# A change to a kernel

A Trainium2 kernel in raw Bass for eight cores. Each change is traced through the code before it is run; then its result is given, and at the end why.

## The inputs

From the reference program:

~~~python
D_MODEL = 1024
BATCH = 8
SEQ = 2048
DEPTH = 1
DEC_BATCH = 128
DEC_SEQ = 4
HG_HEADS = 4
HG_DK = 128
HG_DV = 128
HG_WIDTH = HG_HEADS * HG_DK
GDN_HEADS = 4
GDN_DK = 128
GDN_DV = 128
GDN_QK = GDN_HEADS * GDN_DK
GDN_V = GDN_HEADS * GDN_DV
CONV_W = 4
CONV_CH = 2 * GDN_QK + GDN_V
MEM_LEN = 256
MEM_HEADS = 4
MEM_HD = 128
MEM_WIDTH = MEM_HEADS * MEM_HD
N_BRANCH = 3
FF_RAW = -(-8 * D_MODEL // 3)
FFN_HIDDEN = -(-FF_RAW // 256) * 256
IN_WIDTH = 4 * HG_WIDTH + CONV_CH + GDN_V + 2 * GDN_HEADS + MEM_WIDTH + N_BRANCH * D_MODEL
CHUNK = 64
EPS = 1e-6
F32 = jnp.float32
def setup_inputs(seed: int = 0) -> dict:
    key = jax.random.key(seed)
    ks = iter(jax.random.split(key, 32))
    def nrm(shape, scale):
        return jax.random.normal(next(ks), shape, F32) * scale
    def gain(shape):
        return 1.0 + nrm(shape, 0.05)
    a_log = jnp.log(jax.random.uniform(next(ks), (DEPTH, GDN_HEADS), F32, 1.0, 16.0))
    dtv = jnp.exp(jax.random.uniform(next(ks), (DEPTH, GDN_HEADS), F32,
                                     math.log(1e-3), math.log(1e-1)))
    dt_bias = dtv + jnp.log(-jnp.expm1(-dtv))
    return {
        "x_prompt": nrm((BATCH, SEQ, D_MODEL), 1.0),
        "x_sample": nrm((DEC_BATCH, DEC_SEQ, D_MODEL), 1.0),
        "mem_prompt": nrm((BATCH, MEM_LEN, D_MODEL), 1.0),
        "cache_mem_k": nrm((DEPTH, DEC_BATCH, MEM_LEN, MEM_HEADS, MEM_HD), 1.0),
        "cache_mem_v": nrm((DEPTH, DEC_BATCH, MEM_LEN, MEM_HEADS, MEM_HD), 1.0),
        "state_hgrn": nrm((DEPTH, DEC_BATCH, HG_HEADS, HG_DK, HG_DV), 0.5),
        "state_gdn": nrm((DEPTH, DEC_BATCH, GDN_HEADS, GDN_DK, GDN_DV), 0.1),
        "state_gdn_conv": nrm((DEPTH, DEC_BATCH, CONV_W - 1, CONV_CH), 1.0),
        "hg_lb_logits": nrm((DEPTH + 1, HG_WIDTH), 0.5),
        "g_pre_mix": gain((DEPTH, D_MODEL)),
        "w_in": nrm((DEPTH, D_MODEL, IN_WIDTH), D_MODEL ** -0.5),
        "w_conv": nrm((DEPTH, CONV_W, CONV_CH), 0.5),
        "a_log": a_log,
        "dt_bias": dt_bias,
        "g_hg_out": gain((DEPTH, HG_WIDTH)),
        "g_gdn_out": gain((DEPTH, GDN_DV)),
        "g_mem": gain((DEPTH, D_MODEL)),
        "w_mem_kv": nrm((DEPTH, D_MODEL, 2 * MEM_WIDTH), D_MODEL ** -0.5),
        "w_br_hg": nrm((DEPTH, HG_WIDTH, D_MODEL), HG_WIDTH ** -0.5),
        "w_br_gdn": nrm((DEPTH, GDN_V, D_MODEL), GDN_V ** -0.5),
        "w_br_mem": nrm((DEPTH, MEM_WIDTH, D_MODEL), MEM_WIDTH ** -0.5),
        "w_out": nrm((DEPTH, D_MODEL, D_MODEL), D_MODEL ** -0.5),
        "g_post_mix": gain((DEPTH, D_MODEL)),
        "g_pre_ffn": gain((DEPTH, D_MODEL)),
        "w_ffn_in": nrm((DEPTH, D_MODEL, 2 * FFN_HIDDEN), D_MODEL ** -0.5),
        "w_ffn_out": nrm((DEPTH, FFN_HIDDEN, D_MODEL), FFN_HIDDEN ** -0.5),
        "g_post_ffn": gain((DEPTH, D_MODEL)),
    }
~~~

## The kernel

This version passes the check below. Parts that the changes do not touch are left out, as marked.

~~~python
import numpy as np
import ml_dtypes
import concourse.bass as bass
import concourse.mybir as mybir
from concourse.ap import AP
from concourse.bass_utils import run_bass_kernel_spmd
F32 = mybir.dt.float32
BF16 = mybir.dt.bfloat16
AF = mybir.ActivationFunctionType
ALU = mybir.AluOpType
NCORES = 8
D = 1024
# ... lines 13 to 15 left out
NTOK = SEQ + NS * TS
MEM = 256
# ... lines 18 to 21 left out
SB_TOP = 229344
class Sig:
# ... lines 24 to 29 left out
    def up(self, *key):
        self.n += self.step
        if self.filled:
            assert self.count[key] == self.n, (self.sem, key)
        else:
            assert key not in self.count, (self.sem, key)
            self.count[key] = self.n
        return self.sem, self.step
    def at(self, key):
        return self.count[key] if self.filled else 0
# ... lines 40 to 42 left out
    def then_inc(self, sem, step):
        return self
COUNTING = Counting()
class Eng:
# ... lines 47 to 52 left out
    def wait_ge(self, sig, *key):
        if sig is None:
            return
        value = sig.at(key)
        if self.h is None or value <= self.seen.get(id(sig), 0):
            return
        self.flush()
        self.last = (sig.sem, value)
        self.seen[id(sig)] = value
# ... lines 62 to 70 left out
    def dma(self, out, in_):
        if self.h is None:
            return COUNTING
        self.flush()
        return self.h.dma_start(out=out, in_=in_)
# ... lines 76 to 79 left out
    def tr(self, out, in_, ident):
# ... lines 81 to 83 left out
    def act(self, out, in_, func, **kw):
        if self.h is None:
            return COUNTING
        return self.go(self.h.activation(out=out, in_=in_, func=func, **kw))
# ... lines 88 to 91 left out
    def ts(self, out, in0, s1, s2, op0, op1=None):
        if self.h is None:
            return COUNTING
        if op1 is None:
            return self.go(self.h.tensor_scalar(out=out, in0=in0, scalar1=s1, scalar2=None, op0=op0))
        return self.go(self.h.tensor_scalar(out=out, in0=in0, scalar1=s1, scalar2=s2, op0=op0, op1=op1))
# ... lines 98 to 105 left out
    def memset(self, out, val):
        if self.h is None:
            return COUNTING
        return self.go(self.h.memset(out, val))
# ... lines 110 to 118 left out
    before = e.turn.get(bank, (None,))
    e.turn[bank] = (sig,) + key
    return before
class Place:
    def __init__(self, nc):
        self.nc = nc
        self.off = SB_BASE
        self.n = 0
    def at(self, name, shape, dtype, off):
        per = 2 if dtype == BF16 else 4
        for x in shape[1:]:
            per *= x
        assert off % 32 == 0 and off >= SB_BASE and off + per <= SB_TOP, (name, off, per)
        self.n += 1
        self.off = (off + per + 31) // 32 * 32
        return self.nc.alloc_sbuf_tensor_at("%s_%d" % (name, self.n), list(shape), dtype, offset=off)
    def new(self, name, shape, dtype):
        return self.at(name, shape, dtype, self.off)
# ... lines 137 to 203 left out
def build_program():
    nc = bass.Bass("TRN2", target_bir_lowering=False)
    A = Place(nc)
# ... lines 207 to 212 left out
    mem_prompt = din("mem_prompt", [MEM, D])
# ... lines 214 to 219 left out
    g_pre_mix = din("g_pre_mix", [D])
    w_hg = din("w_in_hgrn", [128, 8, 2048])
    w_gd = din("w_in_gdn", [128, 8, 2056])
    w_mq = din("w_in_mem", [128, 8, 512])
    w_gate = din("w_in_gates", [8, 128, 8, 3, 128])
# ... lines 225 to 229 left out
    g_mem = din("g_mem", [D])
    w_mem_kv = din("w_mem_kv", [128, 8, 1024])
    w_br_hg = din("w_br_hg", [128, 4, D])
    w_br_gdn = din("w_br_gdn", [128, 4, D])
    w_br_mem = din("w_br_mem", [128, 4, D])
# ... lines 235 to 242 left out
    lmask_d = din("lmasks", [128, 1024], BF16)
# ... lines 244 to 263 left out
    lmk = A.new("lmk", [128, 8, 128], BF16)
# ... lines 265 to 268 left out
    def C(name, rows=128):
        o, w = CONST_OFFS[name]
        return cst[0:rows, o:o + w]
    VROWS = [
        ("g_pre_mix", g_pre_mix.rearrange("(k p) -> k p", p=128), 8),
        ("g_mem", g_mem.rearrange("(k p) -> k p", p=128), 8),
# ... lines 275 to 290 left out
    assert col <= 128
    for i, name in enumerate(("lb", "oml", "tmp4", "halfoml", "fbias", "noml")):
        VC[name] = 128 + 4 * i
    def vc(name, k=0, n=1):
        c0 = VC[name] + k
        return vec[:, c0:c0 + n]
    k_cst = sig("consts_loaded", 16)
    k_lmk = sig("level_masks_loaded", 16)
    k_vrow = sig("vector_rows_loaded", 16)
# ... lines 300 to 312 stand in the diff
        e.wait_ge(*turn(e, 7, k_dve, "vec"))
        e.tr(PS[7][:, 0:128], vrow[:, :], C("ident")).then_inc(*k_pe.up("vec"))
    def act_consts(e):
        e.wait_ge(k_dve, "t4")
        e.act(vc("tmp4", 0, 4), vc("tmp4", 0, 4), AF.Exp).then_inc(*k_act.up("t4"))
    def dve_consts(e):
        e.memset(vrow[:, :], 0.0).then_inc(*k_dve.up("vrow0"))
        e.wait_ge(k_cst, "cst")
        e.copy(ident_bf[:, :], C("ident")).then_inc(*k_dve.up("ident"))
# ... lines 322 to 327 stand in the diff
        e.ts(vc("tmp4", 0, 4), vc("tmp4", 0, 4), 1.0, None, ALU.add).then_inc(*k_dve.up("t4p"))
        e.wait_ge(k_dve, "t4p")
        e.recip(vc("lb", 0, 4), vc("tmp4", 0, 4)).then_inc(*k_dve.up("lb"))
        e.wait_ge(k_dve, "lb")
        e.ts(vc("oml", 0, 4), vc("lb", 0, 4), -1.0, 1.0, ALU.mult, ALU.add).then_inc(*k_dve.up("oml"))
        e.wait_ge(k_dve, "oml")
        e.ts(vc("halfoml", 0, 4), vc("oml", 0, 4), 0.5, None, ALU.mult).then_inc(*k_dve.up("halfoml"))
        e.wait_ge(k_dve, "halfoml")
        e.tt(vc("fbias", 0, 4), vc("lb", 0, 4), vc("halfoml", 0, 4), ALU.add).then_inc(*k_dve.up("fbias"))
        e.ts(vc("noml", 0, 4), vc("halfoml", 0, 4), -1.0, None, ALU.mult).then_inc(*k_dve.up("vecs"))
    OFF_XNT = A.off
    OFF_OHG = OFF_XNT + 33792
    OFF_OGDN = OFF_OHG + 16896
    OFF_OMEM = OFF_OGDN + 16896
    OFF_MRG = OFF_OMEM + 16896
    OFF_MRG_END = OFF_MRG + 33792
    xnT = A.at("xnT", [128, 8, NTOK], BF16, OFF_XNT)
    ogdnT = A.at("ogdnT", [128, 4, NTOK], BF16, OFF_OHG)
    ohgT = A.at("ohgT", [128, 4, NTOK], BF16, OFF_OGDN)
    omemT = A.at("omemT", [128, 4, NTOK], BF16, OFF_OMEM)
    mrgT = A.at("mrgT", [128, 8, NTOK], BF16, OFF_MRG)
    def x_rows(ti):
# ... lines 350 to 352 left out
    def rows_of(ti):
        return 128 if ti < 16 else 64
    wa_ld = [sig("weights_a_k%d" % k, 16) for k in range(8)]
    wb_ld = [sig("weights_b_k%d" % k, 16) for k in range(8)]
    n_ld = [sig("norm_rows%d" % i, 16) for i in range(3)]
    n_pe = sig("norm_pe")
    n_act = sig("norm_act")
    n_dve = sig("norm_dve")
    class Norm:
        def __init__(self, tag, rows, ntiles, gname, dst, off):
            A.off = off
            self.tag, self.rows, self.ntiles, self.gname, self.dst = tag, rows, ntiles, gname, dst
            self.xb = [A.new("xt%d" % i, [128, D], F32) for i in range(3)]
            self.xs = [A.new("xs%d" % i, [128, D], BF16) for i in range(3)]
            self.junk = [A.new("junk%d" % i, [128, D], BF16) for i in range(3)]
            self.stat = A.new("stat", [128, 96], F32)
    def sp_norm(e, N):
# ... lines 370 to 376 stand in the diff
            rows = rows_of(ti)
            st = lambda c: N.stat[0:rows, c + ti:c + ti + 1]
            xt = N.xb[ti % 3]
            e.wait_ge(n_dve, N.tag, "stat0")
            e.wait_ge(n_ld[ti % 3], N.tag, ti)
            if ti >= 3:
                e.wait_ge(n_act, N.tag, "sq", ti - 3)
            e.act(N.junk[ti % 3][0:rows, :], xt[0:rows, :], AF.Square, accum_out=st(0)).then_inc(*n_act.up(N.tag, "sq", ti))
            yield
            e.wait_ge(n_act, N.tag, "sq", ti)
# ... lines 387 to 397 stand in the diff
        for ti in range(N.ntiles):
# ... lines 399 to 417 stand in the diff
    wqkv = A.new("wqkv", [128, 8, 1536], BF16)
    off_wz = A.off
    wz = A.new("wz", [128, 8, 520], BF16)
    OFF_WHG = A.off
    dgw = A.new("gdgw", [128, 48, 128], BF16)
    cext = A.new("gcext", [128, 12, 3 + WG], BF16)
    cact = A.new("gcact", [128, 8, WG], F32)
    gth = [A.new("gth%d" % i, [128, 2, WG], BF16) for i in range(2)]
    gsqb = A.new("gsq", [128, 8, WG], BF16)
# ... lines 427 to 432 stand in the diff
    PTb = [[A.new("gPT%d_%d" % (i, c), [128, 4, 128], BF16) for c in range(2)] for i in range(2)]
    Vb = [A.new("gVb%d" % c, [128, 4, 128], BF16) for c in range(2)]
    assert A.off - off_lev >= 16384
    off_lnv = A.off
    glnv = A.new("glnv", [128, 4, WG], F32)
    off_qn = A.off
# ... lines 439 to 453 left out
    off_NT = A.off
    NT = [[A.new("gNT%d_%d" % (i, c), [128, 4, 128], BF16) for c in range(2)] for i in range(2)]
    off_kbg = A.off
# ... lines 457 to 460 left out
    PTF = [A.new("gPTF%d" % c, [128, 4, 128], BF16) for c in range(2)]
# ... lines 462 to 473 left out
    whg = A.at("whg", [128, 8, 2048], BF16, OFF_WHG)
    cvs = A.at("gcvs", [128, 12, 64], F32, off_lnv)
    gS0q = [A.at("gS0_%d" % q, [128, 4, 4, 128], F32, off_wqkv + 8192 * q if q < 3 else off_wz) for q in range(4)]
    gS0bf = [A.at("gS0bf%d" % q, [128, 4, 4, 128], BF16, off_lev + 4096 * q) for q in range(4)]
    cmask = A.at("gcmask", [128, 16, 64], F32, off_qn)
    nwm = [A.at("gnwm%d" % i, [128, 4, 4, 64], BF16, off_NT + 2048 * i) for i in range(2)]
    vnm = [A.at("gvnm%d" % i, [64, 4, 4, 128], BF16, (off_lnv, off_kbg)[i]) for i in range(2)]
# ... lines 481 to 521 left out
    def pe_gdn(e):
# ... lines 523 to 529 left out
        def st_b(j):
            (tok0, W, TT, cs, is_s) = GW[j]
            e.wait_ge(n_dve, "x", "dst", 16)
# ... lines 533 to 541 left out
        def st_g(j):
# ... lines 543 to 546 left out
            for c in cs:
                ts = slice(c * TT, (c + 1) * TT)
# ... lines 549 to 565 left out
        def st_a(j):
            (tok0, W, TT, cs, is_s) = GW[j]
            def pair(p):
                ps = bank(g_act, "cx", j, p)
                for cc in range(2):
                    for k in range(8):
                        e.wait_ge(wa_ld[k], "gdn")
# ... lines 573 to 591 left out
            e.wait_ge(n_dve, "x", "dst", 16)
# ... lines 593 to 647 left out
        def st_l(j):
# ... lines 649 to 651 left out
            N = NT[j % 2]
# ... lines 653 to 776 left out
    def act_gdn(e):
# ... lines 778 to 882 left out
        def st_l(j):
# ... lines 884 to 886 left out
            for k in range(1, K):
                nxt = k % 2
                yield
                for c in cs:
# ... lines 891 to 894 left out
                    if k < K - 1:
                        dst = PTb[nxt][c]
                    else:
                        dst = PTF[c]
# ... lines 899 to 952 left out
    def dve_gdn(e):
# ... lines 954 to 1002 left out
        def st_a(j):
            (tok0, W, TT, cs, is_s) = GW[j]
            def act_in(p):
                dst = cact[:, 2 * p:2 * p + 2, 0:W] if p < 4 else vTb[:, 2 * p - 8:2 * p - 6, 0:W]
# ... lines 1007 to 1013 left out
                e.stt(dst, gth[p % 2][:, :, 0:W], 1.0, two(PS[gbk["cact", j, p]], W), ALU.add, ALU.mult).then_inc(*g_dve.up("cact", j, p))
# ... lines 1015 to 1092 left out
        def st_l(j):
# ... lines 1094 to 1096 left out
            e.wait_ge(k_lmk, "lmk")
# ... lines 1098 to 1113 left out
        def st_r(j):
# ... lines 1115 to 1120 left out
            if not is_s:
                for c in cs:
# ... lines 1123 to 1129 left out
                    else:
                        e.wait_ge(g_dve, "zs", j, 1)
                        e.ts(zsg[:, :, 0:W], zsg[:, :, 0:W], gghalf[:, 0:1], None, ALU.mult).then_inc(*g_dve.up("zsg", j))
# ... lines 1133 to 1141 left out
            else:
# ... lines 1143 to 1145 left out
                e.ts(zsg[:, :, 0:W], zsg[:, :, 0:W], gghalf[:, 0:1], None, ALU.mult).then_inc(*g_dve.up("zsg", j))
# ... lines 1147 to 1185 left out
        e.wait_ge(n_dve, "x", "dst", 16)
# ... lines 1187 to 1189 left out
        e.ts(gghalf[:, :], vc("g_gdn", 0, 1), 0.5, None, ALU.mult)
        e.memset(gS32[:, :, :], 0.0)
        e.memset(gSbf[:, :, :], 0.0).then_inc(*g_dve.up("S00"))
        e.wait_ge(g_act, "nA")
        e.ts(gnA[:, :], gnA[:, :], -1.0, None, ALU.mult).then_inc(*g_dve.up("nA"))
# ... lines 1195 to 1205 stand in the diff
            negm = C("negB_s", 64) if is_s else C("negG_p")
            nsm = C("nmaskBs_s", 64) if is_s else C("nmaskGs_p")
            negb = AP(negm.tensor, negm.offset, [list(negm.ap[0]), [0, 4], list(negm.ap[1])])
            nsb = AP(nsm.tensor, nsm.offset, [list(nsm.ap[0]), [0, 4], list(nsm.ap[1])])
            for c in cs:
                e.wait_ge(g_dve, "D1a", j, c)
                e.tt(D1[c][0:TT, :, 0:TT], D1[c][0:TT, :, 0:TT], negb, ALU.add).then_inc(*g_pool.up("D1", j, c))
            for k in range(3 * j, min(3 * j + 3, 22)):
                e.dma(w_ffn_in_h[k], w_ffn_in[k]).then_inc(*c_in.up(k))
                e.dma(w_ffn_out_h[k], w_ffn_out[128 * k:128 * k + 128, :]).then_inc(*c_out.up(k))
# ... lines 1216 to 1221 left out
        def st_p(j):
            (tok0, W, TT, cs, is_s) = GW[j]
            N = NT[j % 2]
            for c in cs:
                idb = AP(ident_bf, 0, [[128, TT], [0, 4], [1, TT]])
                e.wait_ge(g_dve, "NT", j, c)
                e.tt(N[c][0:TT, :, 0:TT], N[c][0:TT, :, 0:TT], idb, ALU.add).then_inc(*g_pool.up("NTI", j, c))
# ... lines 1229 to 1239 left out
        def st_l(j):
            if GW[j][4]:
                e.wait_ge(g_pe, "qs", 8, 1, 1)
                e.wait_ge(g_dve, "kn", 8)
                for k in range(8):
                    e.dma(whg[:, k, :], w_hg[:, k, :]).then_inc(*wb_ld[k].up("hgrn"))
# ... lines 1246 to 1249 left out
    def sp_gdn(e):
        e.wait_ge(g_act, "cvo", 7, 5)
        e.dma(o_conv_p, cvp[:, :, :]).then_inc(*g_cvo[0].up(7))
        e.wait_ge(g_act, "cvo", 8, 5)
        e.dma(o_conv_s, cvs[:, :, :]).then_inc(*g_cvo[1].up(8))
        e.wait_ge(g_pe, "ktr", 8)
        e.wait_ge(g_pe, "qk", 8, 0)
        e.dma(cmask[:, :, :], cmask_d).then_inc(*g_cm.up("cm"))
        for q in range(4):
            e.wait_ge(g_pe, "z", 8 if q == 3 else 7, 1)
            e.wait_ge(g_pe, "c", 8, 5)
            e.dma(gS0q[q][:, :, :, :], st_gdn_in[q]).then_inc(*g_s0[q].up(q))
        for q in range(4):
            e.wait_ge(g_dve, "S0u", 4 * q + 3)
            e.dma(o_gdn_s[q], gS0q[q][:, :, :, :]).then_inc(*g_s0o.up(q))
        e.wait_ge(g_dve, "S", 7, 1)
        e.dma(o_gdn_p, gS32[:, :, :]).then_inc(*g_so.up("S"))
    WH = 256
    A.off = OFF_OMEM
# ... lines 1269 to 1274 left out
    A.off = OFF_WHG_END
# ... lines 1276 to 1305 left out
        for n, (sti, ti) in enumerate(HTL):
# ... lines 1307 to 1426 left out
    def act_hgrn(e):
# ... lines 1428 to 1431 left out
        def stage_a(sti):
# ... lines 1433 to 1436 left out
            for ti in range(ntile):
                e.wait_ge(h_pe, "v", sti, ti)
                e.act(v_sb[0:TT, ti, :], bank()[0:TT, :], AF.Copy).then_inc(*h_act.up("v", sti, ti))
# ... lines 1440 to 1442 left out
            for h in range(4):
                e.wait_ge(h_pe, "f", sti, h)
                e.act(thf[:, h, 0:W], bank()[:, 0:W], AF.Tanh, scale=0.5).then_inc(*h_act.up("thf", sti, h))
            for h in range(4):
                e.wait_ge(h_pe, "g", sti, h)
                e.act(thg[:, h, 0:W], bank()[:, 0:W], AF.Tanh, scale=0.5).then_inc(*h_act.up("thg", sti, h))
            yield
            yield
            for h in range(4):
                e.wait_ge(h_dve, "kk", sti, h)
                e.act(thf[:, h, 0:W], thf[:, h, 0:W], AF.Ln, scale=vc("halfoml", h), bias=vc("fbias", h)).then_inc(*h_act.up("logf", sti, h))
            yield
            yield
            for h in range(4):
                e.wait_ge(h_dve, "G", sti, h)
                e.act(eG[:, h, 0:W], hG[:, h, 0:W], AF.Exp).then_inc(*h_act.up("eG", sti, h))
                e.act(thf[:, h, 0:W], hG[:, h, 0:W], AF.Exp, scale=-1.0).then_inc(*h_act.up("eNG", sti, h))
# ... lines 1460 to 1463 left out
        def stage_b1(n):
# ... lines 1465 to 1468 left out
            e.act(hktok_2[n % 2][0:TT, :, :], PSB[4][0:TT, 0:512].rearrange("p (h d) -> p h d", h=4), AF.Copy).then_inc(*h_act.up("ktok", n))
            yield
            yield
        def stage_b2(n):
            sti, ti = HTL[n]
            (tok0, W, ntile, TT, is_s) = HSTS[sti]
            if not is_s:
                for b in range(2):
                    e.wait_ge(h_dve, "Sm", n, b)
                    e.act(hSbf[:, :, :], hS32[:, :, :], AF.Copy).then_inc(*h_act.up("Sbf", n, b))
                    yield
                e.wait_ge(h_pe, "o", n)
            else:
                for grp in range(4):
# ... lines 1483 to 1485 left out
                    e.act(hS0bf[:, :, :, :], hS0[:, :, :, :], AF.Copy).then_inc(*h_act.up("S0bf", grp))
# ... lines 1487 to 1491 left out
            if n > 0:
                e.wait_ge(h_act, "rstd", n - 1)
            e.act(hlnv[:, 0:nn], PS[2][:, 0:nn], AF.Ln, scale=1.0 / 128, bias=EPS).then_inc(*h_act.up("ln", n))
# ... lines 1495 to 1497 left out
            e.act(hrstd[:, 0:nn], hlnv[:, 0:nn], AF.Exp, scale=-0.5).then_inc(*h_act.up("rstd", n))
# ... lines 1499 to 1501 left out
    def dve_hgrn(e):
# ... lines 1503 to 1506 left out
        def stage_a(sti):
# ... lines 1508 to 1515 left out
            for h in range(4):
# ... lines 1517 to 1519 left out
                e.ts(thg[:, h, 0:W], thg[:, h, 0:W], hghalf[:, h:h + 1], None, ALU.mult).then_inc(*h_dve.up("sg", sti, h))
            yield
            for h in range(4):
                e.wait_ge(h_act, "thf", sti, h)
                e.ts(hkk[:, h, 0:W], thf[:, h, 0:W], vc("noml", h), vc("halfoml", h), ALU.mult, ALU.add).then_inc(*h_dve.up("kk", sti, h))
# ... lines 1525 to 1546 left out
        def stage_b2(n):
# ... lines 1548 to 1584 left out
            e.wait_ge(h_act, "rstd", n)
# ... lines 1586 to 1592 left out
        e.ts(hghalf[:, :], vc("g_hg", 0, 4), 0.5, None, ALU.mult).then_inc(*h_dve.up("ghalf"))
# ... lines 1594 to 1608 left out
    def sp_hgrn(e):
        gdn_done(e)
        for grp in range(4):
            i0 = 4 * grp
            if grp > 0:
                e.wait_ge(h_s0o, grp - 1)
            e.dma(hS0[:, :, :, :], st_hg_in[grp]).then_inc(*h_s0.up(grp))
            e.wait_ge(h_dve, "S0u", grp, 3)
            e.dma(o_hg_s[grp], hS0[:, :, :, :]).then_inc(*h_s0o.up(grp))
# ... lines 1618 to 1632 stand in the diff
    qTs = A.new("mqTs", [128, 4, 64], BF16)
# ... lines 1634 to 1641 stand in the diff
    m_kc = sig("mem_cache_loaded", 16)
    m_kvo = [sig("mem_%s_stored" % s, 16) for s in "kv"]
    MSTS = [(512 * i, h) for i in range(4) for h in range(4)]
    def hgrn_done(e):
        e.wait_ge(h_dve, "o", 16)
        e.wait_ge(h_act, "rstd", 16)
# ... lines 1648 to 1651 left out
    def pe_mem(e):
        pe_norm(e, NM)
        for h in range(4):
            e.wait_ge(*turn(e, h % 2, m_act, "KT", h))
            e.wait_ge(n_dve, "m", "dst", 1)
            for k in range(8):
                e.wait_ge(wa_ld[k], "kv")
                m = e.mm(PS[h % 2][:, 0:MEM], wkv[:, k, h * 128:(h + 1) * 128], memnT[:, k, :], start=(k == 0), stop=(k == 7))
            m.then_inc(*m_pe.up("KT", h))
        for mt in range(2):
            for kv in range(2):
                e.wait_ge(*turn(e, 2 + kv, m_act, "kvo", mt, kv))
                for k in range(8):
                    m = e.mm(PS[2 + kv][:, :], memnT[:, k, mt * 128:(mt + 1) * 128], wkv[:, k, kv * 512:(kv + 1) * 512], start=(k == 0), stop=(k == 7))
                m.then_inc(*m_pe.up("kvo", mt, kv))
        for n, (tok0, h) in enumerate(MSTS):
            par = n % 2
            e.wait_ge(*turn(e, par, m_act, "q", n))
            for k in range(8):
                e.wait_ge(wb_ld[k], "mq")
                m = e.mm(PS[par][:, :], wq[:, k, h * 128:(h + 1) * 128], xnT[:, k, tok0:tok0 + 512], start=(k == 0), stop=(k == 7))
            m.then_inc(*m_pe.up("q", n))
            for c in range(2):
                e.wait_ge(*turn(e, 2 + c, m_act, "E", n, c))
                e.wait_ge(m_act, "q", n)
                e.mm(PS[2 + c][:, :], KT[:, h, c * 128:(c + 1) * 128], mqT[:, par, :]).then_inc(*m_pe.up("s", n, c))
# ... lines 1678 to 1685 left out
            m.then_inc(*m_pe.up("den", n))
        for h in range(4):
# ... lines 1688 to 1690 left out
            m.then_inc(*m_pe.up("qs", h))
        e.wait_ge(*turn(e, 2, m_act, "ETs"))
        for q in range(4):
            i0 = 4 * q
            for ii in range(4):
# ... lines 1696 to 1700 left out
                m.then_inc(*m_pe.up("kt", q, ii))
# ... lines 1702 to 1710 left out
            m.then_inc(*m_pe.up("ks", q))
        e.wait_ge(*turn(e, 3, m_dve, "oms"))
        e.wait_ge(m_act, "ETs")
        for q in range(4):
            i0 = 4 * q
            e.wait_ge(m_kc, "v", q)
            for ii in range(4):
                i = i0 + ii
                for h in range(4):
                    for c in range(2):
                        m = e.mm(PS[3][:, h * 64 + 4 * i:h * 64 + 4 * i + 4], Vc[:, ii, c, h * 128:(h + 1) * 128], ETs[:, c, h, 4 * i:4 * i + 4],
                                 start=(i == 0 and h == 0 and c == 0), stop=(i == 15 and c == 1 and h == 3))
            m.then_inc(*m_pe.up("pv", q))
# ... lines 1724 to 1726 left out
        m.then_inc(*m_pe.up("dens"))
    def act_mem(e):
        hgrn_done(e)
        act_norm(e, NM)
        e.wait_ge(n_dve, "m", "dst", 1)
        for h in range(4):
            e.wait_ge(m_pe, "KT", h)
            e.act(KT[:, h, :], PS[h % 2][:, 0:MEM], AF.Copy).then_inc(*m_act.up("KT", h))
        for mt in range(2):
            for kv in range(2):
                e.wait_ge(m_pe, "kvo", mt, kv)
                e.act(kvo[:, kv, mt, :], PS[2 + kv][:, :], AF.Copy).then_inc(*m_act.up("kvo", mt, kv))
        for n, (tok0, h) in enumerate(MSTS):
            par = n % 2
            e.wait_ge(m_pe, "q", n)
            e.act(mqT[:, par, :], PS[par][:, :], AF.Copy, scale=128.0 ** -0.5).then_inc(*m_act.up("q", n))
            for c in range(2):
                e.wait_ge(m_pe, "s", n, c)
                e.act(mET[:, c, :], PS[2 + c][:, :], AF.Exp).then_inc(*m_act.up("E", n, c))
        for h in range(4):
            e.wait_ge(m_pe, "qs", h)
            e.act(qTs[:, h, :], PS[h % 2][:, 0:64], AF.Copy, scale=128.0 ** -0.5).then_inc(*m_act.up("qs", h))
        for q in range(4):
            for ii in (0, 2):
                e.wait_ge(m_pe, "kt", q, ii)
                e.act(KcT[:, ii, :, :], PSB[0][:, 0:1024].rearrange("p (a m) -> p a m", a=8), AF.Copy).then_inc(*m_act.up("Kt", q, ii))
        e.wait_ge(m_pe, "ks", 3)
# ... lines 1754 to 1759 stand in the diff
            e.copy(Vsb[:, mt, :], kvo[:, 1, mt, :]).then_inc(*m_dve.up("Vsb", mt))
        for n, (tok0, h) in enumerate(MSTS):
            par = n % 2
            e.wait_ge(m_pe, "den", n)
            if n > 0:
# ... lines 1765 to 1768 left out
        for q in range(4):
            for ii in (1, 3):
                e.wait_ge(m_pe, "kt", q, ii)
                e.copy(KcT[:, ii, :, :], PSB[1][:, 0:1024].rearrange("p (a m) -> p a m", a=8)).then_inc(*m_dve.up("Kt", q, ii))
        e.wait_ge(m_pe, "dens")
# ... lines 1774 to 1777 left out
    def pool_mem(e):
        hgrn_done(e)
        e.wait_ge(n_pe, "m", "tr", 1)
        for k in range(8):
            e.dma(wkv[:, k, :], w_mem_kv[:, k, :]).then_inc(*wa_ld[k].up("kv"))
# ... lines 1783 to 1788 stand in the diff
        e.wait_ge(m_pe, "kt", 3, 3)
        for q in range(4):
            if q > 0:
                e.wait_ge(m_pe, "pv", q - 1)
            e.dma(Vc[:, :, :, :], cache_v[q]).then_inc(*m_kc.up("v", q))
    def sp_mem(e):
        hgrn_done(e)
        sp_norm(e, NM)
        e.wait_ge(m_act, "kvo", 1, 1)
# ... lines 1798 to 1809 stand in the diff
    MG = [(fc, t0, W) for fc in range(8) for (t0, W) in TGS]
    r_pe = sig("merge_pe")
    r_act = sig("merge_act")
    r_dve = sig("merge_dve")
    r_pool = sig("merge_pool")
    r_br = [sig("branch_weights_loaded%d" % b, 16) for b in range(3)]
    r_wg = [sig("gate_weights_loaded%d" % i, 16) for i in range(3)]
    def mem_done(e):
        e.wait_ge(m_dve, "oms")
        e.wait_ge(m_act, "ETs")
        e.wait_ge(m_pe, "dens")
        e.wait_ge(m_kvo[0], "k")
        e.wait_ge(m_kvo[1], "v")
    def pe_merge(e):
        for j, (fc, t0, W) in enumerate(MG):
            for b in range(3):
# ... lines 1826 to 1828 left out
                e.wait_ge(r_wg[fc % 3], fc)
                e.wait_ge(m_dve, "oms")
                for k in range(8):
                    m = e.mm(PS[par][:, 0:W], wg[fc % 3][:, k, b, :], xnT[:, k, t0:t0 + W], start=(k == 0), stop=(k == 7))
                m.then_inc(*r_pe.up("g", n))
                e.wait_ge(*turn(e, 2 + par, r_dve, "st", n))
                e.wait_ge(r_br[b], "br")
                for kc in range(4):
                    m = e.mm(PS[2 + par][:, 0:W], wbr[:, b, kc, fc * 128:(fc + 1) * 128], obs[b][:, kc, t0:t0 + W], start=(kc == 0), stop=(kc == 3))
                m.then_inc(*r_pe.up("b", n))
    def act_merge(e):
        mem_done(e)
        for j, (fc, t0, W) in enumerate(MG):
            for b in range(3):
                n = 3 * j + b
                e.wait_ge(r_pe, "g", n)
                if n > 1:
                    e.wait_ge(r_dve, "st", n - 2)
                e.act(mgth[n % 2][:, 0:W], PS[n % 2][:, 0:W], AF.Tanh, scale=0.5).then_inc(*r_act.up("th", n))
            e.wait_ge(r_pool, "ad", n)
            e.act(mrgT[:, fc, t0:t0 + W], mgacc[:, 0:W], AF.Copy, scale=0.5).then_inc(*r_act.up("mr", j))
    def dve_merge(e):
        mem_done(e)
        for j, (fc, t0, W) in enumerate(MG):
            for b in range(3):
                n = 3 * j + b
                e.wait_ge(r_act, "th", n)
                e.wait_ge(r_pe, "b", n)
                if b == 0:
                    if j > 0:
                        e.wait_ge(r_act, "mr", j - 1)
                    dst = mgacc
                else:
                    if n > 1:
# ... lines 1863 to 1881 stand in the diff
                n = 3 * j + b
                e.wait_ge(r_dve, "st", n)
                if b == 2:
                    e.wait_ge(r_pool, "ad", n - 1)
# ... lines 1886 to 1888 left out
    assert OFF_H_END <= OFF_MRG
    OFF_HNT = OFF_MRG_END
    OFF_HNT_END = OFF_HNT + 33792
    hall = A.at("hall", [128, 17, D], F32, OFF_H)
    hnT = A.at("hnT", [128, 8, NTOK], BF16, OFF_HNT)
    A.off = OFF_HNT_END
    gpm = A.new("gpm", [128, D], F32)
    oxt = [A.new("oxt%d" % i, [128, D], F32) for i in range(2)]
    ojk = A.new("ojk", [128, D], BF16)
    ojunk = A.new("ojunk", [128, 512], BF16)
    A.off = OFF_WO + 16384
    ohs = [A.new("ohs%d" % i, [128, D], BF16) for i in range(2)]
# ... lines 1901 to 1906 left out
    def merge_done(e):
        e.wait_ge(r_act, "mr", 39)
        e.wait_ge(r_dve, "st", 119)
        e.wait_ge(r_pool, "ad", 119)
        e.wait_ge(r_pe, "b", 119)
    def ost(ti, c):
        return ostat[0:rows_of(ti), ti, c:c + 1]
    def pe_out(e):
        for ti in range(17 + 2):
            if ti < 17:
                rows = rows_of(ti)
# ... lines 1918 to 1925 left out
            if ti >= 2:
                tj = ti - 2
                rows = rows_of(tj)
# ... lines 1929 to 1933 left out
                m.then_inc(*o_pe.up("tr", tj))
    def act_out(e):
        merge_done(e)
        e.wait_ge(o_dve, "stat0")
        for ti in range(17 + 1):
            if ti < 17:
# ... lines 1940 to 1946 left out
                e.act(ost(ti, 3), ost(ti, 2), AF.Ln, scale=1.0 / D, bias=EPS).then_inc(*o_act.up("ln", ti))
                e.wait_ge(o_act, "ln", ti)
                e.act(ost(ti, 4), ost(ti, 3), AF.Exp, scale=-0.5).then_inc(*o_act.up("rs", ti))
            if ti >= 1:
# ... lines 1951 to 1957 left out
                e.act(ost(tj, 6), ost(tj, 5), AF.Ln, scale=1.0 / D, bias=EPS).then_inc(*o_act.up("ln2", tj))
                e.wait_ge(o_act, "ln2", tj)
                e.act(ost(tj, 7), ost(tj, 6), AF.Exp, scale=-0.5).then_inc(*o_act.up("rs2", tj))
    def dve_out(e):
        merge_done(e)
        e.memset(ostat[:, :, :], 0.0).then_inc(*o_dve.up("stat0"))
        e.wait_ge(o_gpm, "gpm")
        for ti in range(17 + 3):
# ... lines 1966 to 1969 left out
            if 2 <= ti < 19:
# ... lines 1971 to 1973 left out
                if tj > 1:
                    e.wait_ge(o_pe, "tr", tj - 2)
                e.ts(ohs[tj % 2][0:rows, :], hall[0:rows, tj, :], ost(tj, 7), None, ALU.mult).then_inc(*o_dve.up("hs", tj))
# ... lines 1977 to 1982 left out
            if ti >= 3:
# ... lines 1984 to 1986 left out
                e.wait_ge(o_pe, "tr", tj)
                e.tt(hnT[:, :, 128 * tj:128 * tj + rows], src, bc_free(vc("g_pre_ffn", 0, 8), rows), ALU.mult).then_inc(*o_dve.up("hn", tj))
    def pool_out(e):
# ... lines 1990 to 1992 left out
        for j in range(3):
            e.dma(wfi[j][:, :, :, :], w_ffn_in_h[j]).then_inc(*f_wfi[j].up(j))
        for ti in range(17):
# ... lines 1996 to 1999 left out
    def sp_out(e):
        merge_done(e)
        e.dma(gpm[:, :], g_post_mix.partition_broadcast(128)).then_inc(*o_gpm.up("gpm"))
        for ti in range(17):
# ... lines 2004 to 2006 left out
            e.dma(oxt[ti % 2][0:rows, :], x_rows(ti)).then_inc(*n_ld[ti % 2].up("o", ti))
    A.off = OFF_H_END
# ... lines 2009 to 2011 left out
    A.off = OFF_HNT_END
# ... lines 2013 to 2018 left out
    A.off = SB_BASE
# ... lines 2020 to 2042 left out
    def out_done(e):
        e.wait_ge(o_dve, "hn", 16)
        e.wait_ge(o_act, "rs2", 16)
        e.wait_ge(o_pe, "tr", 16)
        e.wait_ge(o_pool, "h", 16)
    def pe_ffn(e):
        e.wait_ge(o_dve, "hn", 16)
        yc = 0
        for p, (p0, PW) in enumerate(PASSES):
            for m in FM[p]:
# ... lines 2053 to 2055 left out
                for u in range(2):
                    e.wait_ge(*turn(e, par + u, f_dve, "s2" if u == 0 else "at", m))
# ... lines 2058 to 2061 left out
            for tl in range(4 + (PW > 512)):
                rows = rows_of(4 * p + tl)
                for half in range(2):
                    b = 4 + 2 * (tl % 2) + half
                    e.wait_ge(*turn(e, b, f_dve, "y", yc, half))
                    e.wait_ge(f_dve, "at", FM[p][-1])
# ... lines 2068 to 2072 left out
    def act_ffn(e):
        out_done(e)
        yc = 0
        for p, (p0, PW) in enumerate(PASSES):
            for m in FM[p]:
# ... lines 2078 to 2081 left out
                e.act(fth[:, 0:SW], PS[2 * (m % 2)][:, 0:SW], AF.Tanh, scale=0.5).then_inc(*f_act.up("th", m))
            for tl in range(4 + (PW > 512)):
                rows = rows_of(4 * p + tl)
                for half in range(2):
                    e.wait_ge(f_pe, "y", yc, half)
                    e.wait_ge(f_dve, "stat0", yc)
# ... lines 2088 to 2091 left out
                e.act(fstat[0:rows, 3:4], fstat[0:rows, 2:3], AF.Ln, scale=1.0 / D, bias=EPS).then_inc(*f_act.up("ln", yc))
                e.wait_ge(f_act, "ln", yc)
                e.act(fstat[0:rows, 3:4], fstat[0:rows, 3:4], AF.Exp, scale=-0.5).then_inc(*f_act.up("rs", yc))
                yc += 1
    def dve_ffn(e):
        out_done(e)
        yc = 0
        for p, (p0, PW) in enumerate(PASSES):
            for m in FM[p]:
                (_, nb, j, _, s0, SW) = FB[m]
                e.wait_ge(f_act, "th", m)
                if m > 0:
                    e.wait_ge(f_dve, "at", m - 1)
# ... lines 2105 to 2107 left out
                e.stt(actT[:, j, s0:s0 + SW], fs2[:, 0:SW], 0.5, PS[2 * (m % 2) + 1][:, 0:SW], ALU.mult, ALU.mult).then_inc(*f_dve.up("at", m))
            for tl in range(4 + (PW > 512)):
# ... lines 2110 to 2113 left out
                e.memset(fstat[:, :], 0.0).then_inc(*f_dve.up("stat0", yc))
# ... lines 2115 to 2124 left out
    def pool_ffn(e):
        out_done(e)
        yc = 0
        for p, (p0, PW) in enumerate(PASSES):
            for j in range(22):
# ... lines 2130 to 2132 left out
                if nb > 2:
                    e.dma(wfi[nb % 3][:, :, :, :], w_ffn_in_h[j]).then_inc(*f_wfi[nb % 3].up(nb))
                if p == 0:
                    e.dma(wfo(j), w_ffn_out_h[j]).then_inc(*f_wfo.up(j))
            for tl in range(4 + (PW > 512)):
                ti = 4 * p + tl
                rows = rows_of(ti)
# ... lines 2140 to 2143 left out
    def sp_ffn(e):
        out_done(e)
        e.dma(gpf[:, :], g_post_ffn.partition_broadcast(128)).then_inc(*f_gpf.up("gpf"))
        for yc, (p, tl) in enumerate(YT):
            ti = 4 * p + tl
            e.wait_ge(f_pool, "y", yc)
            if ti < 16:
                e.dma(y_prompt[128 * ti:128 * ti + 128, :], fyt[yc % 2][:, :]).then_inc(*f_y[yc % 2].up(yc))
            else:
                e.dma(y_sample[:, :], fyt[yc % 2][0:64, :]).then_inc(*f_y[yc % 2].up(yc))
# ... lines 2154 to 2163 left out
    def pe_program(e):
        pe_consts(e)
        pe_norm(e, NX)
        pe_gdn(e)
        pe_hgrn(e)
        pe_mem(e)
        pe_merge(e)
# ... lines 2171 to 2178 stand in the diff
        act_merge(e)
# ... lines 2180 to 2187 stand in the diff
        dve_merge(e)
# ... lines 2189 to 2194 stand in the diff
        pool_merge(e)
# ... lines 2196 to 2202 stand in the diff
        sp_mem(e)
        sp_out(e)
        sp_ffn(e)
        e.flush()
    for program in (pe_program, act_program, dve_program, pool_program, sp_program):
# ... lines 2208 to 2233 left out
def kernel(**inputs):
# ... lines 2235 to 2239 left out
    weights = {
# ... lines 2241 to 2245 left out
        "w_br_hg": pk(inputs["w_br_hg"][0]),
        "w_br_gdn": pk(inputs["w_br_gdn"][0]),
        "w_br_mem": pk(inputs["w_br_mem"][0]),
# ... lines 2249 to 2297 left out
~~~

## The check

Each version is built for the chip and then run in the instruction-level simulator with its race detector on. The run must end, and the outputs must be finite and agree with the reference within bounds. A version can fail by a data race, a semaphore race, a deadlock, NaN or inf, wrong values, a read of memory that it has not written, or a refusal by the build. The simulator fills memory that was never written with NaN and refuses most reads of bytes that still belong to an earlier tile. The race detector takes semaphore waits and drains, with what follows from them, as order. Queue order serves between TensorE's matmuls and transposes, except in the row-tile case below; on another engine it does not order a compute instruction's write after an earlier compute instruction's read, whatever the distance. It also counts as data races, when nothing orders them, two engines on one PSUM bank and 32-partition quadrant, reads included; two matmuls from different row tiles of one tiling mode into one bank and quadrant; and two Pool instructions in which different Q7 cores both read or both write the same 16 partitions, the cores being counted from each operand's start partition. A wait on an engine's compute instruction covers its earlier compute instructions. Most reads of SBUF or PSUM bytes last written under another tensor's name are refused, padding included.

## Change 1, to the kernel above

~~~diff
--- before.py
+++ after.py
@@ -300,13 +300,14 @@
     k_pe = sig("consts_pe")
     k_act = sig("consts_act")
     k_dve = sig("consts_dve")
-    def sp_consts(e):
+    def pool_consts(e):
         e.dma(cst[:, :], consts_d).then_inc(*k_cst.up("cst"))
-        e.dma(lmk[:, :, :].rearrange("p k t -> p (k t)"), lmask_d).then_inc(*k_lmk.up("lmk"))
         e.wait_ge(k_dve, "vrow0")
         for name, src, n in VROWS:
             c0 = VC[name]
             e.dma(vrow[c0:c0 + n, 0:src.shape[-1]], src).then_inc(*k_vrow.up(name))
+    def pool_masks(e):
+        e.dma(lmk[:, :, :].rearrange("p k t -> p (k t)"), lmask_d).then_inc(*k_lmk.up("lmk"))
     def pe_consts(e):
         e.wait_ge(k_cst, "cst")
         e.wait_ge(k_vrow, "dt_bias")
@@ -322,6 +323,7 @@
         e.memset(ones_bf[:, :], 1.0).then_inc(*k_dve.up("ones"))
         e.wait_ge(k_pe, "vec")
         e.copy(vec[:, 0:128], PS[7][:, 0:128]).then_inc(*k_dve.up("vec"))
+    def dve_bounds(e):
         e.wait_ge(k_dve, "vec")
         e.tt(vc("tmp4", 0, 4), vc("l1", 0, 4), vc("l0", 0, 4), ALU.subtract).then_inc(*k_dve.up("t4"))
         e.wait_ge(k_act, "t4")
@@ -370,7 +372,7 @@
         for ti in range(N.ntiles):
             rows = rows_of(ti)
             if ti >= 3:
-                e.wait_ge(n_act, N.tag, "xs", ti - 3)
+                e.wait_ge(n_dve, N.tag, "xs", ti - 3)
             e.dma(N.xb[ti % 3][0:rows, :], N.rows(ti)).then_inc(*n_ld[ti % 3].up(N.tag, ti))
     def act_norm(e, N):
         def chain(ti):
@@ -387,11 +389,6 @@
             e.act(st(32), st(0), AF.Ln, scale=1.0 / D, bias=EPS).then_inc(*n_act.up(N.tag, "ln", ti))
             e.wait_ge(n_act, N.tag, "ln", ti)
             e.act(st(64), st(32), AF.Exp, scale=-0.5).then_inc(*n_act.up(N.tag, "rstd", ti))
-            e.wait_ge(n_act, N.tag, "rstd", ti)
-            if ti >= 3:
-                e.wait_ge(n_pe, N.tag, "tr", ti - 3)
-            e.act(N.xs[ti % 3][0:rows, :], xt[0:rows, :], AF.Copy, scale=st(64)).then_inc(*n_act.up(N.tag, "xs", ti))
-            yield
             yield
         staggered([chain(ti) for ti in range(N.ntiles)], 3)
     def pe_norm(e, N):
@@ -399,19 +396,28 @@
             rows = rows_of(ti)
             e.wait_ge(k_dve, "ones")
             e.wait_ge(*turn(e, ti % 3, n_dve, N.tag, "dst", ti))
-            e.wait_ge(n_act, N.tag, "xs", ti)
+            e.wait_ge(n_dve, N.tag, "xs", ti)
             for k in range(8):
                 t = e.tr(PSB[ti % 3][:, k * 128:k * 128 + rows], N.xs[ti % 3][0:rows, k * 128:(k + 1) * 128], ident_bf[0:rows, 0:rows])
             t.then_inc(*n_pe.up(N.tag, "tr", ti))
+    def dve_stat(e, N):
+        e.memset(N.stat[:, :], 0.0).then_inc(*n_dve.up(N.tag, "stat0"))
     def dve_norm(e, N):
-        e.memset(N.stat[:, :], 0.0).then_inc(*n_dve.up(N.tag, "stat0"))
+        def scale(ti):
+            rows = rows_of(ti)
+            e.wait_ge(n_act, N.tag, "rstd", ti)
+            if ti >= 3:
+                e.wait_ge(n_pe, N.tag, "tr", ti - 3)
+            e.ts(N.xs[ti % 3][0:rows, :], N.xb[ti % 3][0:rows, :], N.stat[0:rows, 64 + ti:65 + ti], None, ALU.mult).then_inc(*n_dve.up(N.tag, "xs", ti))
+        scale(0)
         for ti in range(N.ntiles):
             rows = rows_of(ti)
+            if ti + 1 < N.ntiles:
+                scale(ti + 1)
             src = PSB[ti % 3][:, 0:1024].rearrange("p (k t) -> p k t", k=8)[:, :, 0:rows]
             e.wait_ge(k_dve, "vec")
             e.wait_ge(n_pe, N.tag, "tr", ti)
             e.tt(N.dst[:, :, 128 * ti:128 * ti + rows], src, bc_free(vc(N.gname, 0, 8), rows), ALU.mult).then_inc(*n_dve.up(N.tag, "dst", ti))
-    NX = Norm("x", x_rows, 17, "g_pre_mix", xnT, OFF_OHG)
     WG = 256
     A.off = OFF_OGDN
     off_wqkv = A.off
@@ -427,6 +433,8 @@
     OFF_WHG_END = OFF_WHG + 32768
     assert A.off >= OFF_WHG_END
     off_lev = A.off
+    NX = Norm("x", x_rows, 17, "g_pre_mix", xnT, off_lev)
+    A.off = off_lev
     D1 = [A.new("gD1_%d" % c, [128, 4, 128], F32) for c in range(2)]
     T1 = [A.new("gT1_%d" % c, [128, 4, 128], BF16) for c in range(2)]
     Tn = [[A.new("gTn%d_%d" % (i, c), [128, 4, 128], BF16) for c in range(2)] for i in range(2)]
@@ -1195,11 +1203,9 @@
         gdn_all(st_l, st_r, st_g, st_a, st_p, st_b)
     def pool_gdn(e):
         for k in range(8):
-            e.wait_ge(n_pe, "x", "tr", 16)
-            e.wait_ge(n_dve, "x", "dst", 16)
+            e.dma(wqkv[:, k, :], w_gd[:, k, 0:1536]).then_inc(*wa_ld[k].up("gdn"))
             e.dma(wz[:, k, :], w_gd[:, k, 1536:2056]).then_inc(*g_wz.up(k))
-        for k in range(8):
-            e.dma(wqkv[:, k, :], w_gd[:, k, 0:1536]).then_inc(*wa_ld[k].up("gdn"))
+        pool_masks(e)
         e.dma(crow[:, :, :, :], st_conv_in).then_inc(*g_crow.up("crow"))
         def st_g(j):
             (tok0, W, TT, cs, is_s) = GW[j]
@@ -1618,15 +1624,9 @@
         e.wait_ge(h_dve, "Sm", 15, 1)
         e.dma(o_hg_p, hS32[:, :, :]).then_inc(*h_so.up("S"))
     A.off = OFF_MRG
-    memnT = A.new("memnT", [128, 8, MEM], BF16)
-    off_m = A.off
-    NM = Norm("m", lambda ti: mem_prompt[128 * ti:128 * ti + 128, :], 2, "g_mem", memnT, off_m)
-    A.off = off_m
-    wkv = A.new("wkv", [128, 8, 1024], BF16)
     wq = A.new("wmq", [128, 8, 512], BF16)
     KT = A.new("mKT", [128, 4, MEM], BF16)
     Vsb = A.new("mVsb", [128, 2, 512], BF16)
-    kvo = A.new("mkvo", [128, 2, 2, 512], F32)
     mqT = A.new("mqT", [128, 2, 512], BF16)
     mET = A.new("mET", [128, 2, 512], BF16)
     mrden = A.new("mrden", [128, 512], F32)
@@ -1634,8 +1634,14 @@
     ETs = A.new("mETs", [128, 2, 4, 64], BF16)
     off_kc = A.off
     Kc = A.at("mKc", [128, 4, 2, 512], BF16, off_kc)
+    Vc = A.at("mVc", [128, 4, 2, 512], BF16, off_kc)
     KcT = A.new("mKcT", [128, 4, 8, 128], BF16)
-    Vc = A.at("mVc", [128, 4, 2, 512], BF16, off_kc)
+    off_mk = A.off
+    kvo = A.new("mkvo", [128, 2, 2, 512], F32)
+    memnT = A.new("memnT", [128, 8, MEM], BF16)
+    off_m = A.off
+    wkv = A.new("wkv", [128, 8, 1024], BF16)
+    NM = Norm("m", lambda ti: mem_prompt[128 * ti:128 * ti + 128, :], 2, "g_mem", memnT, off_m)
     m_pe = sig("mem_pe")
     m_act = sig("mem_act")
     m_dve = sig("mem_dve")
@@ -1754,6 +1760,7 @@
         e.act(ETs[:, :, :, :].rearrange("p c h t -> p (c h t)"), PS[2][:, :], AF.Exp).then_inc(*m_act.up("ETs"))
     def dve_mem(e):
         hgrn_done(e)
+        dve_stat(e, NM)
         dve_norm(e, NM)
         for mt in range(2):
             e.wait_ge(m_act, "kvo", mt, 1)
@@ -1783,6 +1790,9 @@
         for k in range(8):
             e.dma(wq[:, k, :], w_mq[:, k, :]).then_inc(*wb_ld[k].up("mq"))
         for q in range(4):
+            if q == 1:
+                e.wait_ge(m_pe, "kvo", 1, 1)
+                pool_merge_weights(e)
             if q > 0:
                 e.wait_ge(m_pe, "kt", q - 1, 3)
             e.dma(Kc[:, :, :, :], cache_k[q]).then_inc(*m_kc.up("k", q))
@@ -1798,12 +1808,14 @@
         e.dma(o_mk.rearrange("(mt p) c -> p mt c", p=128), kvo[:, 0, :, :]).then_inc(*m_kvo[0].up("k"))
         e.dma(o_mv.rearrange("(mt p) c -> p mt c", p=128), kvo[:, 1, :, :]).then_inc(*m_kvo[1].up("v"))
     TGS = [(0, 512), (512, 512), (1024, 512), (1536, 512), (2048, 64)]
-    A.off = OFF_MRG_END
-    wbr = A.new("wbr", [128, 3, 4, D], BF16)
-    wg = [A.new("wgate%d" % i, [128, 8, 3, 128], BF16) for i in range(3)]
+    assert off_mk <= OFF_MRG_END + 4096
+    A.off = OFF_MRG_END + 4096
     mgth = [A.new("mgth%d" % i, [128, 512], F32) for i in range(2)]
     mgacc = A.new("mgacc", [128, 512], F32)
     mgterm = A.new("mgterm", [128, 512], F32)
+    wg = [A.new("wgate%d" % i, [128, 8, 3, 128], BF16) for i in range(3)]
+    wbr = A.new("wbr", [128, 3, 4, D], BF16)
+    assert A.off <= SB_TOP - 20480
     OFF_WO = A.off
     wo = A.new("wo", [128, 8, D], BF16)
     obs = (ohgT, ogdnT, omemT)
@@ -1863,19 +1875,20 @@
                         e.wait_ge(r_pool, "ad", n - 1 if b == 2 else n - 2)
                     dst = mgterm
                 e.stt(dst[:, 0:W], mgth[n % 2][:, 0:W], 1.0, PS[2 + n % 2][:, 0:W], ALU.add, ALU.mult).then_inc(*r_dve.up("st", n))
+    def load_gates(e, fc):
+        if fc > 2:
+            e.wait_ge(r_pe, "g", 3 * (5 * (fc - 3) + 4) + 2)
+        e.dma(wg[fc % 3][:, :, :, :], w_gate[fc]).then_inc(*r_wg[fc % 3].up(fc))
+    def pool_merge_weights(e):
+        load_gates(e, 0)
+        for b, wsrc in enumerate((w_br_hg, w_br_gdn, w_br_mem)):
+            e.dma(wbr[:, b, :, :], wsrc).then_inc(*r_br[b].up("br"))
+        load_gates(e, 1)
     def pool_merge(e):
         mem_done(e)
-        def load(fc):
-            if fc > 2:
-                e.wait_ge(r_pe, "g", 3 * (5 * (fc - 3) + 4) + 2)
-            e.dma(wg[fc % 3][:, :, :, :], w_gate[fc]).then_inc(*r_wg[fc % 3].up(fc))
-        for b, wsrc in enumerate((w_br_hg, w_br_gdn, w_br_mem)):
-            e.dma(wbr[:, b, :, :], wsrc).then_inc(*r_br[b].up("br"))
-        load(0)
-        load(1)
         for j, (fc, t0, W) in enumerate(MG):
             if j % 5 == 0 and fc + 2 < 8:
-                load(fc + 2)
+                load_gates(e, fc + 2)
             if j % 5 == 1:
                 e.dma(wo[:, fc, :], w_out[:, fc, :]).then_inc(*wb_ld[fc].up("wo"))
             for b in (1, 2):
@@ -2171,8 +2184,8 @@
         pe_out(e)
         pe_ffn(e)
     def act_program(e):
+        act_norm(e, NX)
         act_consts(e)
-        act_norm(e, NX)
         act_gdn(e)
         act_hgrn(e)
         act_mem(e)
@@ -2180,8 +2193,10 @@
         act_out(e)
         act_ffn(e)
     def dve_program(e):
+        dve_stat(e, NX)
         dve_consts(e)
         dve_norm(e, NX)
+        dve_bounds(e)
         dve_gdn(e)
         dve_hgrn(e)
         dve_mem(e)
@@ -2189,6 +2204,7 @@
         dve_out(e)
         dve_ffn(e)
     def pool_program(e):
+        pool_consts(e)
         pool_gdn(e)
         pool_hgrn(e)
         pool_mem(e)
@@ -2196,7 +2212,6 @@
         pool_out(e)
         pool_ffn(e)
     def sp_program(e):
-        sp_consts(e)
         sp_norm(e, NX)
         sp_gdn(e)
         sp_hgrn(e)
~~~

### Trace

1. Hunks in order.
 - `sp_consts` becomes `pool_consts` (`cst`, vector rows) plus `pool_masks` (`lmk`), on the Pool queue. Semaphores `k_cst`, `k_vrow`, `k_lmk`.
 - `dve_bounds` is split from `dve_consts`.
 - `sp_norm` waits `n_dve` "xs" instead of `n_act` "xs".
 - `act_norm` loses the scaling; `pe_norm` waits `n_dve` "xs"; `dve_norm` gains `scale`; `dve_stat` is split off.
 - `NX` moves from `OFF_OHG` to `off_lev`.
 - `pool_gdn` loses two norm waits and interleaves `wqkv` with `wz`.
 - The memory-branch buffers are reordered, with `NM` and `wkv` last.
 - `pool_mem` prefetches `wg[0]`, `wbr`, `wg[1]` at q = 1.
 - The merge buffers are reordered and shifted by 4096.
 - `load_gates` and `pool_merge_weights` are new.
 - ACT runs the norm before its constants; DVE runs stat, consts, norm, bounds; Pool starts with `pool_consts`.

2. Can the start lock up? Pool issues `cst`, waits `vrow0` and issues the rows. DVE does the `stat` memset, then `vrow0`, and waits `cst`. PE waits `cst` and the rows, then transposes into bank 7; DVE copies `vec`. ACT begins with `n_dve` "stat0", DVE's first instruction. ACT's wait on `t4` now stands behind its whole norm, and `t4` behind DVE's whole norm. DVE's norm needs only `rstd` from ACT, which comes before ACT's `t4` wait. No cycle.

3. The norm loop by hand, 17 tiles, three slots. DVE order is xs0, xs1, dst0, xs2, dst1, xs3, dst2, and so on to xs16, dst15, dst16.
 - xs3 waits rstd3 and tr0. rstd3 needs sq3, which needs load 3, which waits xs0. xs0 needs rstd0.
 - Could ACT put sq3 ahead of rstd0? `staggered` is not printed. A chain now has two working pieces, sq then ln/rstd, and rstd was already in the second piece, so removing one trailing `yield` does not move rstd0 later in its own chain.
 - tr3 needs xs3 and dst0 (bank 0); dst0 is well before. Middle: xs9 waits tr6, whose bank 0 needs dst3, already issued. Last: dst16 waits tr16, which needs xs16 and dst13. The loop drains.

4. Data order of the moved scaling. Does DVE read `xb` safely? It waits `rstd` of that tile; ACT computes it after sq, which waited `n_ld`, so the load is ordered. Is slot reuse by SP safe against ACT's read? SP waits xs(ti-3), which follows rstd(ti-3), which follows sq(ti-3). DVE overwriting `xs` waits `tr` of ti-3, PE's last read. The `n_ld` increments are likewise behind ACT's wait on the previous value. The operand `N.stat[0:rows, 64+ti:65+ti]` is a [rows, 1] fp32 pointer scalar with an fp32 SBUF input from the same start partition; the Trainium skill on the Vector engine allows that, and bf16 SBUF output is ordinary.

5. Semaphore counts: `n_dve` and `k_dve` are raised by DVE alone. `k_dve` order remains vrow0, ident, ones, vec, t4, and so on. `k_vrow` has many DMAs outstanding and is waited on at "dt_bias"; its place as the last row lies in unprinted lines, which the diff leaves alone.

6. `NX` at `off_lev`: 3·4096 + 3·2048 + 3·2048 + 384 = 24960 bytes. D1 through Vb is 4096+2048+4096+4096+2048 = 16384, `glnv` takes it to 20480, and `NX` runs 4480 bytes past `off_qn`. Who may write there while the norm runs?
 - DVE opens GDN with `e.wait_ge(n_dve, "x", "dst", 16)`, which covers its own reads of `xb` and `stat` and, through tr16, PE's reads.
 - ACT reaches GDN only past `e.wait_ge(k_dve, "t4")`. With `dve_bounds` placed after `dve_norm`, t4 follows dst16, so ACT is ordered after every norm access, its own included.
 - PE writes PSUM only. Pool's `st_g` waits `D1a`, a DVE result. SP's GDN DMAs wait on late GDN events.

7. Pool's early DMAs without the removed waits. `wqkv` is 24576 and `wz` 8320, from `OFF_OGDN`; both end at `OFF_WHG`, below `off_lev`. The old `NX` reached 24960 − 16896 = 8064 bytes into `wqkv`, which explains the old waits; the overlap is gone. `crow` is also loaded without a wait, and its address is in unprinted lines. It is loaded at the start and stays live for the sample window, so sharing bytes with D1 or `glnv` is not indicated. This stays a doubt, not a finding.

8. `lmk` now arrives after the weights; DVE's `st_l` has `e.wait_ge(k_lmk, "lmk")`. Other readers are not visible.

9. Memory layout, relative to `OFF_MRG`: wq 0–8192, KT, Vsb, mqT, mET, mrden to 18432, qTs 18944, ETs 19968, Kc/Vc to 28160, KcT to 36352 = `off_mk`. The assertion needs 36352 ≤ 33792 + 4096 = 37888: holds. kvo to 44544, memnT to 48640, wkv to 65024, `NM` 48640–73600.
 - `wkv` covers `xb`, xs0 and xs1. Its load waits `n_pe` "m" tr 1, which follows xs0 and xs1, hence the sq reads. Closed.
 - `wq` no longer touches `NM`, so its load needs nothing more than `hgrn_done`. Vc over Kc keeps its wait on kt 3,3.

10. Merge layout: mgth 37888–41984, mgacc and mgterm to 46080, wg 46080–64512, wbr 64512–89088, wo to 105472, ohs to 109568.
 - Prefetched bytes: wg[0] 46080–52224 over memnT and wkv; wg[1] to 58368 over wkv; wbr over the tail of wkv, xs, junk and stat. Pool waits `m_pe` kvo(1,1), PE's last read of memnT and wkv, and PE itself waited dst 1, which brings in every norm access.
 - Does anything write there later in the branch? Everything else ends at 44544. No.
 - wbr from 73600 up is newly written before `mem_done`. HGRN data may lie there; Pool passed `hgrn_done`, with DVE o 16 and ACT rstd 16 printed and four lines unprinted.
 - mgth and mgacc lie over kvo and memnT; ACT and DVE run `mem_done`, including both `m_kvo` stores, first. `mrgT` lies over KcT and Kc, covered by "dens" and "oms".

11. Deadlock through the prefetch? PE's kvo products come before any Kc use and need wkv, already queued. Then Pool proceeds to Kc 1. `r_wg` order: 0, 1, then 2 at j = 0, 3 at j = 5 waiting g 14; last, fc 7 at j = 25 waits g 74. The new functions are closures called after definition.

12. Space: the limit `A.off <= SB_TOP - 20480` equals wo 16384 plus ohs 4096. `OFF_MRG` cannot be formed, as `SB_BASE` and the constants are unprinted. The out buffers from 67584 end at 82944, under wo at 89088. Growth is 4096.

13. Weighing: every printed hazard is ordered. The riskiest new access is the `wbr` prefetch over norm and weight bytes, closed by `e.wait_ge(m_pe, "kvo", 1, 1)`; next is `NX` inside GDN scratch, closed for ACT by the `t4` wait. Remaining doubts are `crow`'s address, the unprinted `hgrn_done` lines and total space. The forecast is a pass.

Verdict before the run: it passes the check (chance of passing: 78 in 100).

### Result

The version passed the check. It also gave the right result on a Trainium2 chip.

## Why change 1 passed

A near version failed with a data race:

~~~text
RaceCondition: Single-core race (core 0)
WRITE(mKcT_150_192) without proper synchronization with prior op READ(mkvo_152_194) that updates mem_k_stored to 16, but this WRITE only waited on mem_k_stored >= 0. The prior op is SDMA packets on HWDGE queue of SP (qSPDynamicHW) engines 0,1,2,3,4,5,6,7,8,9,10,11,12,13,14,15 (#40 on engine 0).
Prior Instruction I-15986 :  SP DMACopy out=[dt.float32@new_mem_k_set:[[512, 128], [65536, 2], [1, 512]]] in=[dt.float32@mkvo_152_194_set:[[2048, 128], [512, 2], [1, 512]]] queue=qSPDynamicHW mode=Copy oob_is_err=True cce_op=AluOpType.bypass single_packet=False ant_dge_precooked=True  update:S[mem_k_stored]+=16
[cut]
~~~

From that version to this one:

~~~diff
--- before.py
+++ after.py
@@ -1635,6 +1635,6 @@
     off_kc = A.off
     Kc = A.at("mKc", [128, 4, 2, 512], BF16, off_kc)
+    Vc = A.at("mVc", [128, 4, 2, 512], BF16, off_kc)
     KcT = A.new("mKcT", [128, 4, 8, 128], BF16)
-    Vc = A.at("mVc", [128, 4, 2, 512], BF16, off_kc)
     off_mk = A.off
     kvo = A.new("mkvo", [128, 2, 2, 512], F32)
~~~

The easiest place to break is the new position of `kvo`. `Place.at` sets `self.off` to the end of the buffer just placed, whatever address it was given. So an aliasing `at` decides where the next `new` lands.

In this version `Vc` is placed at `off_kc` before `KcT`. Counting from `OFF_MRG`, `Kc` and `Vc` take 19968 to 28160, `KcT` 28160 to 36352, and `off_mk` is 36352. `kvo` then takes 36352 to 44544, clear of `KcT`.

In the near version `Vc` came after `KcT` and pulled `A.off` back to 28160. `kvo`, 8192 bytes, therefore lay exactly on `KcT`. The message names that pair: a write of `mKcT` against the SP store's read of `mkvo`, with only `mem_k_stored >= 0` waited on. In the printed code the waits on `m_kvo` stand in `mem_done`, after the branch. The DMA page says a transfer's data is finished only at its full semaphore count. The assertion on `off_mk` holds for 28160 too, so it would not have caught this.

The kernel before the change also placed `Vc` last, but there `kvo` already had its own place before `Kc`, and `A.off = OFF_MRG_END` followed the branch. The early `wbr` and `wg` loads are held by `e.wait_ge(m_pe, "kvo", 1, 1)`. The chip run gave the right result.

The trace in hindsight. The forecast was right. Step 9 decided it: "KcT to 36352 = `off_mk`" and "kvo to 44544" are the correct places, though it never said that `Place.at` moves the offset, so the trap in the order of `Vc` and `KcT` went unnamed.

Step 10 is false in "mgth and mgacc lie over kvo and memnT". mgth and mgacc end at 44032 and memnT begins at 44544, so they cover only kvo; mgterm, 44032 to 46080, reaches memnT. `mem_done` still orders all three.

Step 3 rested on the unprinted `staggered`, step 7 on the unprinted address of `crow`, step 10 on unprinted lines of `hgrn_done`, and step 12 on an unformed total. The pass settles that the build fits and that the checker saw no race at these places.

To carry over. When buffers are reordered under an allocator whose explicit-address call also moves the running offset, recompute the offset after each aliased placement before placing the next buffer. Then compare the result with every buffer still being read by a DMA.
